# Weight-prefetch ring order and the placement of the ln1 scale and shift rows in the MoE phase

A Trainium2 kernel in Tile, reviewed for correctness before it was run.

## The reference

~~~python
import math
import jax
import jax.numpy as jnp
from jax import lax
import numpy as np
D_MODEL = 1024
BATCH = 1
SEQ = 512
DEPTH = 1
CHUNK = 64
GMLP_GROUPS = 8
GMLP_GROUP_DIM = 64
GMLP_WIDTH = GMLP_GROUPS * GMLP_GROUP_DIM
GMLP_BLOCK = 128
DIFF_HEADS = 8
DIFF_QK_DIM = 64
DIFF_V_DIM = 2 * DIFF_QK_DIM
DIFF_QK_WIDTH = DIFF_HEADS * 2 * DIFF_QK_DIM
DIFF_WIDTH = DIFF_HEADS * DIFF_V_DIM
Q_BLOCK = 128
N_GROUPS = 4
EXPERTS_PER_GROUP = 8
N_EXPERTS = N_GROUPS * EXPERTS_PER_GROUP
EXPERT_TOPK = 2
EXPERT_HIDDEN = 512
DISPATCH_BLOCK = 256
ALPHA = (2.0 * DEPTH) ** 0.25
BETA = (8.0 * DEPTH) ** -0.25
LN_EPS = 1e-5
RMS_EPS = 1e-5
OFF_U = 0
OFF_V = OFF_U + GMLP_WIDTH
OFF_Q = OFF_V + GMLP_WIDTH
OFF_K = OFF_Q + DIFF_QK_WIDTH
OFF_VAL = OFF_K + DIFF_QK_WIDTH
OFF_GA = OFF_VAL + DIFF_WIDTH
OFF_GB = OFF_GA + D_MODEL
IN_WIDTH = OFF_GB + D_MODEL
kernel_name = 'hybrid_gmlp_diffattn_hmoe_deepnorm'
def _layer_norm(x, g, b):
    xf = x.astype(jnp.float32)
    mu = jnp.mean(xf, axis=-1, keepdims=True)
    var = jnp.mean(jnp.square(xf - mu), axis=-1, keepdims=True)
    return ((xf - mu) * lax.rsqrt(var + LN_EPS)).astype(x.dtype) * g + b
def _spatial_gating(u, v, ln_g, ln_b, w_s, b_s):
    B, S, _ = u.shape
    n_blk = S // GMLP_BLOCK
    v = _layer_norm(v, ln_g, ln_b)
    v = v.reshape(B, n_blk, GMLP_BLOCK, GMLP_GROUPS, GMLP_GROUP_DIM)
    chunk_id = jnp.arange(GMLP_BLOCK) // CHUNK
    causal = chunk_id[:, None] >= chunk_id[None, :]
    w = jnp.where(causal[None], w_s, 0)
    mixed = jnp.einsum('gts,bnsgc->bntgc', w, v) + b_s.T[:, :, None]
    return u * mixed.reshape(B, S, GMLP_WIDTH)
def _diff_attention(q, k, v, lam, subln_g, lambda_init):
    B, S = q.shape[0], q.shape[1]
    n_blk = S // Q_BLOCK
    q = jnp.transpose(q * (DIFF_QK_DIM ** -0.5), (0, 2, 3, 1, 4))
    k = jnp.transpose(k, (0, 2, 3, 1, 4))
    v = jnp.transpose(v, (0, 2, 1, 3))
    q_blocks = jnp.moveaxis(q.reshape(B, DIFF_HEADS, 2, n_blk, Q_BLOCK, DIFF_QK_DIM), 3, 0)
    slopes = 2.0 ** (-8.0 * jnp.arange(1, DIFF_HEADS + 1, dtype=jnp.float32) / DIFF_HEADS)
    key_pos = jnp.arange(S)
    lam = lam.astype(jnp.float32)
    def one_block(args):
        q_blk, i = args
        q_pos = i * Q_BLOCK + jnp.arange(Q_BLOCK)
        visible = (key_pos[None, :] // CHUNK) <= (q_pos[:, None] // CHUNK)
        dist = jnp.abs(q_pos[:, None] - key_pos[None, :]).astype(jnp.float32)
        alibi = -slopes[:, None, None] * dist
        s = jnp.einsum('bhcqd,bhckd->bhcqk', q_blk, k).astype(jnp.float32) + alibi[None, :, None]
        s = jnp.where(visible, s, -jnp.inf)
        p = jax.nn.softmax(s, axis=-1)
        a = p[:, :, 0] - lam * p[:, :, 1]
        return jnp.einsum('bhqk,bhkd->bhqd', a.astype(v.dtype), v)
    out = lax.map(one_block, (q_blocks, jnp.arange(n_blk)))
    out = jnp.transpose(out, (1, 0, 3, 2, 4)).reshape(B, S, DIFF_HEADS, DIFF_V_DIM)
    of = out.astype(jnp.float32)
    of = of * lax.rsqrt(jnp.mean(jnp.square(of), axis=-1, keepdims=True) + RMS_EPS)
    out = of.astype(v.dtype) * subln_g * (1.0 - lambda_init)
    return out.reshape(B, S, DIFF_WIDTH)
def _token_mixer(h, layer, w_in, b_in, sg_ln_g, sg_ln_b, sg_w, sg_b, w_branch_a,
                 lam_q1, lam_k1, lam_q2, lam_k2, subln_g, w_branch_b, w_out):
    B, S, _ = h.shape
    def proj(lo, hi):
        return h @ w_in[:, lo:hi] + b_in[lo:hi]
    u = jax.nn.gelu(proj(OFF_U, OFF_V), approximate=False)
    v = jax.nn.gelu(proj(OFF_V, OFF_Q), approximate=False)
    y_a = _spatial_gating(u, v, sg_ln_g, sg_ln_b, sg_w, sg_b) @ w_branch_a
    q = proj(OFF_Q, OFF_K).reshape(B, S, DIFF_HEADS, 2, DIFF_QK_DIM)
    k = proj(OFF_K, OFF_VAL).reshape(B, S, DIFF_HEADS, 2, DIFF_QK_DIM)
    val = proj(OFF_VAL, OFF_GA).reshape(B, S, DIFF_HEADS, DIFF_V_DIM)
    lambda_init = 0.8 - 0.6 * math.exp(-0.3 * layer)
    lam = (jnp.exp(jnp.sum((lam_q1 * lam_k1).astype(jnp.float32)))
           - jnp.exp(jnp.sum((lam_q2 * lam_k2).astype(jnp.float32))) + lambda_init)
    y_b = _diff_attention(q, k, val, lam, subln_g, lambda_init) @ w_branch_b
    g_a = jax.nn.sigmoid(proj(OFF_GA, OFF_GB))
    g_b = jax.nn.sigmoid(proj(OFF_GB, IN_WIDTH))
    return (g_a * y_a + g_b * y_b) @ w_out
def _hier_moe(x, w_group, b_group, w_expert, b_expert, w_gate, w_up, w_down):
    B, S, D = x.shape
    t = x.reshape(B * S, D)
    T = B * S
    g_logits = (t @ w_group).astype(jnp.float32) + b_group.astype(jnp.float32)
    g_sel = jnp.argmax(g_logits, axis=-1)
    g_w = jnp.take_along_axis(jax.nn.softmax(g_logits, axis=-1), g_sel[:, None], axis=-1)
    e_logits = ((t @ w_expert).astype(jnp.float32) + b_expert.astype(jnp.float32))
    e_logits = e_logits.reshape(T, N_GROUPS, EXPERTS_PER_GROUP)
    e_logits = jnp.take_along_axis(e_logits, g_sel[:, None, None], axis=1)[:, 0]
    top_v, top_i = lax.top_k(e_logits, EXPERT_TOPK)
    top_w = jax.nn.softmax(top_v, axis=-1) * g_w
    expert_id = (g_sel[:, None] * EXPERTS_PER_GROUP + top_i).astype(jnp.int32)
    A = T * EXPERT_TOPK
    flat_e = expert_id.reshape(A)
    flat_w = top_w.reshape(A)
    flat_tok = jnp.arange(A, dtype=jnp.int32) // EXPERT_TOPK
    order = jnp.argsort(flat_e)
    sorted_e = flat_e[order]
    counts = jnp.zeros((N_EXPERTS,), jnp.int32).at[flat_e].add(1)
    padded = (counts + DISPATCH_BLOCK - 1) // DISPATCH_BLOCK * DISPATCH_BLOCK
    start = jnp.cumsum(counts) - counts
    pad_end = jnp.cumsum(padded)
    pad_start = pad_end - padded
    dest = pad_start[sorted_e] + jnp.arange(A, dtype=jnp.int32) - start[sorted_e]
    P = A + N_EXPERTS * DISPATCH_BLOCK
    n_blocks = P // DISPATCH_BLOCK
    slot_tok = jnp.zeros((P,), jnp.int32).at[dest].set(flat_tok[order])
    slot_w = jnp.zeros((P,), jnp.float32).at[dest].set(flat_w[order])
    block_start = jnp.arange(n_blocks, dtype=jnp.int32) * DISPATCH_BLOCK
    block_e = jnp.minimum(jnp.searchsorted(pad_end, block_start, side='right'), N_EXPERTS - 1)
    def expert_block(args):
        tok, wgt, e = args
        xb = t[tok]
        hb = jax.nn.silu(xb @ w_gate[e]) * (xb @ w_up[e])
        return (hb @ w_down[e]) * wgt[:, None].astype(xb.dtype)
    out = lax.map(expert_block, (slot_tok.reshape(n_blocks, DISPATCH_BLOCK),
                                 slot_w.reshape(n_blocks, DISPATCH_BLOCK), block_e))
    y = jnp.zeros_like(t).at[slot_tok].add(out.reshape(P, D))
    return y.reshape(B, S, D)
def setup_inputs(seed: int = 0) -> dict:
    key = jax.random.key(seed)
    ks = jax.random.split(key, 32)
    L = DEPTH
    def nrm(k, shape, scale):
        return jax.random.normal(k, shape, jnp.float32) * scale
    col_scale = np.ones((IN_WIDTH,), np.float32)
    col_scale[OFF_VAL:OFF_GA] = BETA
    return {
        'x': nrm(ks[0], (BATCH, SEQ, D_MODEL), 1.0),
        'w_in': nrm(ks[1], (L, D_MODEL, IN_WIDTH), D_MODEL ** -0.5) * jnp.asarray(col_scale),
        'b_in': nrm(ks[2], (L, IN_WIDTH), 0.01),
        'sg_ln_g': 1.0 + nrm(ks[3], (L, GMLP_WIDTH), 0.05),
        'sg_ln_b': nrm(ks[4], (L, GMLP_WIDTH), 0.01),
        'sg_w': nrm(ks[5], (L, GMLP_GROUPS, GMLP_BLOCK, GMLP_BLOCK), GMLP_BLOCK ** -0.5),
        'sg_b': 1.0 + nrm(ks[6], (L, GMLP_GROUPS, GMLP_BLOCK), 0.1),
        'w_branch_a': nrm(ks[7], (L, GMLP_WIDTH, D_MODEL), BETA * GMLP_WIDTH ** -0.5),
        'lam_q1': nrm(ks[8], (L, DIFF_QK_DIM), 0.1),
        'lam_k1': nrm(ks[9], (L, DIFF_QK_DIM), 0.1),
        'lam_q2': nrm(ks[10], (L, DIFF_QK_DIM), 0.1),
        'lam_k2': nrm(ks[11], (L, DIFF_QK_DIM), 0.1),
        'subln_g': 1.0 + nrm(ks[12], (L, DIFF_V_DIM), 0.05),
        'w_branch_b': nrm(ks[13], (L, DIFF_WIDTH, D_MODEL), BETA * DIFF_WIDTH ** -0.5),
        'w_out': nrm(ks[14], (L, D_MODEL, D_MODEL), BETA * D_MODEL ** -0.5),
        'ln1_g': 1.0 + nrm(ks[15], (L, D_MODEL), 0.05),
        'ln1_b': nrm(ks[16], (L, D_MODEL), 0.01),
        'w_group': nrm(ks[17], (L, D_MODEL, N_GROUPS), D_MODEL ** -0.5),
        'b_group': nrm(ks[18], (L, N_GROUPS), 0.01),
        'w_expert': nrm(ks[19], (L, D_MODEL, N_EXPERTS), D_MODEL ** -0.5),
        'b_expert': nrm(ks[20], (L, N_EXPERTS), 0.01),
        'w_gate': nrm(ks[21], (L, N_EXPERTS, D_MODEL, EXPERT_HIDDEN), D_MODEL ** -0.5),
        'w_up': nrm(ks[22], (L, N_EXPERTS, D_MODEL, EXPERT_HIDDEN), D_MODEL ** -0.5),
        'w_down': nrm(ks[23], (L, N_EXPERTS, EXPERT_HIDDEN, D_MODEL), BETA * EXPERT_HIDDEN ** -0.5),
        'ln2_g': 1.0 + nrm(ks[24], (L, D_MODEL), 0.05),
        'ln2_b': nrm(ks[25], (L, D_MODEL), 0.01),
    }
def reference(x, w_in, b_in, sg_ln_g, sg_ln_b, sg_w, sg_b, w_branch_a,
              lam_q1, lam_k1, lam_q2, lam_k2, subln_g, w_branch_b, w_out,
              ln1_g, ln1_b, w_group, b_group, w_expert, b_expert,
              w_gate, w_up, w_down, ln2_g, ln2_b):
    h = x
    for layer in range(DEPTH):
        mix = _token_mixer(h, layer, w_in[layer], b_in[layer], sg_ln_g[layer], sg_ln_b[layer],
                           sg_w[layer], sg_b[layer], w_branch_a[layer],
                           lam_q1[layer], lam_k1[layer], lam_q2[layer], lam_k2[layer],
                           subln_g[layer], w_branch_b[layer], w_out[layer])
        h = _layer_norm(ALPHA * h + mix, ln1_g[layer], ln1_b[layer])
        ffn = _hier_moe(h, w_group[layer], b_group[layer], w_expert[layer], b_expert[layer],
                        w_gate[layer], w_up[layer], w_down[layer])
        h = _layer_norm(ALPHA * h + ffn, ln2_g[layer], ln2_b[layer])
    return h
_drawn_inputs = setup_inputs
def setup_inputs(seed=0):
    import zlib
    import numpy as np
    out = dict(_drawn_inputs(seed))
    spreads = {}
    factors = {'b_in': 3.443,
     'sg_ln_g': 8.0,
     'sg_ln_b': 8.0,
     'sg_b': 3.427,
     'lam_q1': 2.839,
     'lam_k1': 8.0,
     'lam_q2': 8.0,
     'subln_g': 5.12,
     'ln1_b': 3.901,
     'b_group': 5.622,
     'b_expert': 6.095,
     'ln2_b': 5.621}
    for name, (base, spread) in spreads.items():
        noise = np.random.default_rng([zlib.crc32(name.encode()), seed]).standard_normal(out[name].shape)
        drawn = base * np.exp(spread * noise) if base else spread * noise
        out[name] = jnp.asarray(drawn.astype(out[name].dtype))
    for name, factor in factors.items():
        out[name] = (out[name] * factor).astype(out[name].dtype)
    return out
~~~

## The kernel before

This version passed the check below.

Parts that the change does not touch are left out, as marked.

~~~python
import math
from contextlib import ExitStack
import concourse.bass as bass
import concourse.tile as tile
from concourse import mybir
from concourse.bass import ds
from concourse._compat import with_exitstack
F32 = mybir.dt.float32
F32R = mybir.dt.float32r
BF = mybir.dt.bfloat16
F16 = mybir.dt.float16
I32 = mybir.dt.int32
U32 = mybir.dt.uint32
AF = mybir.ActivationFunctionType
OP = mybir.AluOpType
AX = mybir.AxisListType.X
PS = bass.MemoryType.PSUM
T = 512
D = 1024
NT = 4
HEADS = 8
E = 32
FF = 512
CAP = 64
ALPHA = 2.0 ** 0.25
LAM_INIT = 0.8 - 0.6 * math.exp(-0.3 * 0)
EPS = 1e-5
BIG = 1e30
OVERFLOW_AFTER = 12
HSCALE, WSCALE = 2.0 ** 10, 2.0 ** 14
SCRATCH = 1024
OFF_Q, OFF_K, OFF_VAL, OFF_GA, OFF_GB = 1024, 2048, 3072, 4096, 5120
def dram(ap, offset, dims):
    return bass.AP(tensor=ap.tensor, offset=ap.offset + offset, ap=dims)
@with_exitstack
def hybrid_block(ctx: ExitStack, tc: tile.TileContext, x, w_in, b_in, sg_ln_g, sg_ln_b, sg_w, sg_b,
# ... lines 37 to 41 left out
    V, S, G, P = nc.vector, nc.scalar, nc.gpsimd, nc.tensor
    psum = ctx.enter_context(tc.tile_pool(name="psum", bufs=1, space=PS))
    def bank(tag):
        return psum.tile([128, 512], F32, name="ps_" + tag, tag=tag, bufs=4)
# ... lines 46 to 48 left out
    const = ctx.enter_context(tc.tile_pool(name="const", bufs=1, side="left"))
    ident = const.tile([128, 128], F32, name="ident")
# ... lines 51 to 53 left out
    eps_c = const.tile([128, 1], F32, name="eps_c")
    G.memset(eps_c, EPS)
    def bcast(pool, src, off, n, name, **kw):
        t = pool.tile([128, n], F32, name=name, **kw)
        G.dma_start(t, dram(src, off, [[0, 128], [1, n]]))
        return t
    RS = const.tile([128, NT, E], F32, name="RS")
    O1 = const.tile([128, NT, E], F32, name="O1")
    Wm = const.tile([128, NT, E], F32, name="Wm")
    def mkpool(stack, name, side):
        return stack.enter_context(tc.tile_pool(name=name, bufs=1, side=side, reuse_waits="tile"))
    big = mkpool(ctx, "big", "right")
    def slot(tag, dtype=F32, shape=(128, 4, 512)):
# ... lines 67 to 77 left out
        return pool.tile(list(shape), dtype, name="s" + tag, tag=tag)
    g1 = ExitStack()
    gp1 = mkpool(g1, "gp1", "left")
    idle = gp1.tile([128, 256], BF, name="idle")
    V.memset(idle, 0.0)
    def warm_up(n):
        pw = bank("w")
        for i in range(n):
            P.matmul(pw[:, :256], lhsT=idle[:, :128], rhs=idle, start=True, stop=True)
    def split(src, hi, lo):
        S.copy(hi, src)
        V.tensor_sub(lo, src, hi.bitcast(F32))
# ... lines 90 to 92 left out
    def wload(parts):
        raw = big.tile([128, 2, 512], F32, name="wraw", tag="raw", bufs=2)
# ... lines 95 to 98 left out
        return raw
    def wsplit(raw, nsplit=3):
        w = slot(f"W{wcount[0] % nsplit}", F32R, [128, 2] + list(raw.shape[1:]))
        wcount[0] += 1
# ... lines 103 to 108 left out
    for i in range(2):
        big.tile([128, 2, 512], F32, name="wraw", tag="raw", bufs=2)
    W_ = [slot(f"W{i}", F32R) for i in range(3)]
    X = [slot(f"X{i}", F32R) for i in range(4)]
    O = [slot(f"O{i}") for i in range(4)]
# ... lines 114 to 124 left out
    uu = gp1.tile([128, NT, 512], F32, name="uu")
    vv = gp1.tile([128, NT, 512], F32, name="vv")
    strip = gp1.tile([128, 2, 32], F32, name="strip")
# ... lines 128 to 134 left out
    dist = qp.tile([128, 512], F32, name="dist")
# ... lines 136 to 138 left out
    aT = [(ap.tile([128, n], F32R, name=f"aTh{g}"), ap.tile([128, n], F32R, name=f"aTl{g}"))
# ... lines 140 to 142 left out
    brow = gp1.tile([49, 128], F32, name="brow")
    G.dma_start(brow[0:48, :], dram(b_in, 0, [[128, 48], [1, 128]]))
    G.dma_start(brow[48:49, :], subln_g)
    bcol = const.tile([128, 49], F32, name="bcol")
    sub8 = const.tile([128, 1], F32, name="sub8")
# ... lines 148 to 152 left out
    lam = const.tile([128, 1], F32, name="lam")
    lbuf = ap.tile([128, 512], F32, name="lbuf", tag="e30")
# ... lines 155 to 172 left out
    def unit_load(i):
# ... lines 174 to 176 left out
        if isinstance(parts, int):
            u, k4 = divmod(parts, 8)
            uraw[i] = big.tile([128, 4, 256], F32, name="wraw", tag="raw", bufs=2)
# ... lines 180 to 260 left out
    def take_qk(u, c, ps):
        h = 2 * u + c % 2
        if c < 2:
            qk[h] = [qp.tile([128, 2, T], F32R, name="QS", bufs=3), qp.tile([128, 2, T], F32R, name="K1", bufs=3),
                     qp.tile([128, T], F32R, name="kl", bufs=3)]
        QS, K1, kl = qk[h]
        hi = qp.tile([128, T], F32R, name="qh" if c < 2 else "kh", bufs=2)
        lo = qp.tile([128, T], F32R, name="ql", bufs=2) if c < 2 else kl
# ... lines 269 to 279 left out
    def project_v(u):
        vh = qp.tile([128, NT, 256], F32R, name="vh", bufs=2)
        vl = qp.tile([128, NT, 256], F32R, name="vl", bufs=2)
        bv = bcast(qp, b_in, OFF_VAL + u * 256, 256, "bval")
        raw = [bank("acc") for _ in range(2)]
        for k4 in range(2):
            hi, lo = unit(6 * u + 4 + k4)
            for t in range(NT):
# ... lines 288 to 295 left out
                if k4 == 1 and t % 2:
                    t2 = t // 2
                    vf = qp.tile([128, 2, 256], F32, name="vf", bufs=1)
# ... lines 299 to 304 left out
    def head_bias(h):
        if h < HEADS:
            biases[h] = ap.tile([128, 512], F32, name="bias", tag="bias")
            G.tensor_scalar(biases[h], dist, -8.0 * 2.0 ** -(h + 1), None, op0=OP.mult)
    o32 = []
    def head_steps(base, h, QS, K1, kl, vh, vl, at_once=False):
        ee, small = {}, {}
        def begin():
            small.update({n: ap.tile([128, 8], F32, name=n, bufs=2) for n in ("nmx", "sm", "ra")})
        def scores(qt):
# ... lines 315 to 322 left out
            ee[qt] = [ap.tile([128, nk], F32, name=f"e{qt}{c}", tag=f"e{qt}{c}") for c in range(2)]
# ... lines 324 to 385 left out
    def mean_squares(o32):
        pm = bank("w")
        for r in range(2):
            sq = [ap.tile([128, T], F32, name="sq", tag=tag) for tag in ("e30", "e31", "bias", "sq")]
# ... lines 390 to 395 left out
    def sublayer_norm(o32, pm):
        hw = gp.tile([128, 2, HEADS, 128], F32, name="hw")
        hsel = gp.tile([128, HEADS, 128], F32R, name="hsel")
        rms = gp.tile([128, T], F32R, name="rms")
        rinv = gp.tile([128, 2, T], F32, name="rinv")
        low = gp.tile([128, 2], F32, name="low")
        G.iota(hw[:, 0].rearrange("p (r c) n -> p r c n", r=2), pattern=[[1, 2], [32, 4], [0, 128]], base=0,
               channel_multiplier=-1, allow_small_or_imprecise_dtypes=True)
        V.tensor_scalar(hw[:, 1], hw[:, 0], -16.0, None, op0=OP.is_equal)
        V.scalar_tensor_tensor(hsel, hw[:, 0], 0.0, hw[:, 1], op0=OP.is_equal, op1=OP.add)
        G.memset(low[:, 0:1], -1.0)
        G.memset(low[:, 1:2], 1.0)
# ... lines 408 to 413 left out
        S.activation(rinv[:, 1], rms.bitcast(F32), AF.Copy, scale=low[:, 0:1])
        V.scalar_tensor_tensor(rms, rinv[:, 0], low[:, 1:2], rinv[:, 1], op0=OP.mult, op1=OP.add)
        on = []
        for h in range(HEADS):
            pb = bank("w")
            P.matmul(pb, lhsT=hsel[:, h], rhs=rms, start=True, stop=True)
            on.append(gp.tile([128, T], F32, name="on", bufs=2))
# ... lines 421 to 438 left out
    def project_uv(part, dst, manual):
# ... lines 440 to 451 left out
        for t in range(NT):
            V.tensor_tensor(dst[:, t], acc[t], buv, op=OP.add)
            S.activation(dst[:, t], dst[:, t], AF.Gelu)
    ms = []
# ... lines 456 to 465 left out
    Z = [slot(f"Z{i}", F32R) for i in range(2)]
# ... lines 467 to 477 left out
    bsr = gp.tile([8, 128], F32, name="bsr")
# ... lines 479 to 481 left out
    bs = gp.tile([128, 8], F32, name="bs")
    V.tensor_copy(bs, pb[:, :8])
    wsr = gp.tile([128, 8, 128], F32, name="wsr")
# ... lines 485 to 487 left out
    for g in range(2):
# ... lines 489 to 491 left out
        th = gp.tile([128, 4, 128], F32R, name=f"wsh{g}")
        tl = gp.tile([128, 4, 128], F32R, name=f"wsl{g}")
        split(pt.rearrange("p (a b) -> p a b", a=4), th, tl)
        wsT.append((th, tl))
    vvh = gp.tile([128, NT, 512], F32R, name="vvh")
    vvl = gp.tile([128, NT, 512], F32R, name="vvl")
    def norm_stats(pool, src, nchunk, name):
        st = pool.tile([128, nchunk, 6], F32, name=name + "st", bufs=2)
        for i in range(nchunk):
            V.bn_stats(st[:, i], src[:, i * 512:(i + 1) * 512])
        return norm_finish(pool, st, name)
    def norm_finish(pool, st, name):
        mv = pool.tile([128, 2], F32, name=name + "mv", bufs=2)
        V.bn_aggr(mv, st)
        rstd = pool.tile([128, 1], F32, name=name + "rstd", bufs=2)
        S.activation(rstd, mv[:, 1:2], AF.Sqrt, bias=eps_c)
        V.reciprocal(rstd, rstd)
        return mv[:, 0:1], rstd
    for t in range(NT):
        mean, rstd = norm_stats(gp, vv[:, t], 1, "sg")
        V.scalar_tensor_tensor(vv[:, t], vv[:, t], mean, sgg, op0=OP.subtract, op1=OP.mult)
        V.scalar_tensor_tensor(vv[:, t], vv[:, t], rstd, sgb, op0=OP.mult, op1=OP.add)
        split(vv[:, t], vvh[:, t], vvl[:, t])
    for g in range(8):
# ... lines 516 to 518 left out
        mm3(po, wsT[g // 4][0][:, g % 4], wsT[g // 4][1][:, g % 4], vvh[:, :, gs], vvl[:, :, gs], True, True)
        V.scalar_tensor_tensor(vv[:, :, gs], po, bs[:, g:g + 1], uu[:, :, gs], op0=OP.add, op1=OP.mult)
    for f in range(4):
        pt = bank("w")
# ... lines 523 to 533 left out
    h = [hp.tile([128, D], F32, name=f"h{t}") for t in range(NT)]
    sTp = mkpool(ctx, "sTp", "left")
    S_ = [slot(f"S{i}", F32R) for i in range(4)]
    sT = [(S_[f // 2][:, 2 * (f % 2)], S_[f // 2][:, 2 * (f % 2) + 1]) for f in range(8)]
    slot("E1")
    slot("E2")
    mv = mkpool(ctx, "mv", "left")
    p4 = ExitStack()
    rp0 = mkpool(p4, "rp0", "left")
# ... lines 543 to 546 left out
    def big4(i, name, shape=(128, 2, T)):
        return (rp1 if i else rp0).tile(list(shape), F32, name=name, tag=f"t{i}")
    big4(0, "part")
    LA = rq.tile([128, NT, 40], F32, name="LA")
    M8 = rq.tile([128, NT, 2, 8], F32, name="M8")
    wb = rq.tile([128, NT, E], F32, name="wb")
    gx = rq.tile([128, NT, 8], F32, name="gx")
    gw = rq.tile([128, 3, NT], F32, name="gw")
    G.memset(LA, -BIG)
    ring = ["E0", "E1", "E2", "O0", "O1", "O2", "O3", "Z0", "Z1", "X0", "X1", "X2", "X3", "S0", "S1"]
    chunks, loaded = {}, set()
    def ring_at(i):
        return ring[(i - 2) % len(ring)]
    NP = E // 2
    order = [(p, c) for p in range(NP - 2) for c in range(12)]
    for cs in ((0, 8), (8, 10), (10, 12)):
        order += [(p, c) for p in (NP - 2, NP - 1) for c in range(*cs)]
    where = {pc: i for i, pc in enumerate(order)}
    def chunk_load(dst, i, kk):
        p, c = order[i]
        if c < 8:
            src = dram((w_gate, w_up)[c // 4], (2 * p * D + 256 * (c % 4) + 128 * kk) * FF,
                       [[FF, 128], [D * FF, 2], [1, FF]])
        elif p < NP - 1 or c < 10:
            src = dram(w_down, (2 * p * FF + 256 * (c % 2) + 128 * kk) * D + 512 * ((c - 8) // 2),
                       [[D, 128], [FF * D, 2], [1, 512]])
        else:
            for j in range(2):
                nc.sync.dma_start(dst[:, j].rearrange("p (k c) -> p k c", k=4),
                                  dram(w_down, (2 * p + j) * FF * D + 512 + 256 * (c - 10) + 128 * kk,
                                       [[D, 128], [128 * D, 4], [1, 128]]))
            return
        nc.sync.dma_start(dst, src)
    held = {}
    def halves(tag):
        if tag not in held:
            if tag == "raw":
                held[tag] = [big.tile([128, 2, 512], F32, name="craw", tag="raw", bufs=2) for _ in range(2)]
# ... lines 585 to 589 left out
        return held[tag]
    def load_half(i, kk):
        if (i, kk) not in loaded:
            loaded.add((i, kk))
            if i not in chunks:
                chunks[i] = [None, None]
            if i == 1:
                chunks[i][kk] = halves(("F1", "raw")[kk])[kk]
            else:
                chunks[i][kk] = halves(ring_at(i) if i else "F0")[kk]
            chunk_load(chunks[i][kk], i, kk)
    def load_chunks(i0, i1):
        for i in range(i0, min(i1, 12 * (E // 2))):
            for kk in range(2):
                load_half(i, kk)
    def chunk(p, r, j, k):
        return chunks[where[p, r + k // 2]][k % 2][:, j]
    front = [(w_in, k2 * 256, 6144, OFF_GB, 512) for k2 in range(3, 4)]
    for n in range(2):
# ... lines 609 to 612 left out
        front += [(w_in, k2 * 256, 6144, OFF_GA + n * 512, 512) for k2 in range(4)]
    w_out0 = len(front)
    front += [(w_out, (v % 4) * 256, 1024, (v // 4) * 512, 512) for v in range(8)]
    raws, units = {}, {}
    def front_load(i):
        if i < len(front):
            raws[i] = wload([front[i]])
            c = i - w_out0 + 10
            if 5 <= c < 15:
                load_chunks(c, c + 1)
    def front_split(i):
        if i < len(front):
            v = i - w_out0
            if v >= 5:
                ring.append(f"W{wcount[0] % 3}")
            if v == 7:
                ring[-2:] = ["S2", ring[-2], "S3", ring[-1], "raw"]
            units[i] = wsplit(raws.pop(i))
    def front_unit(i):
        front_split(i + 2)
        front_load(i + 4)
        return units[i]
    desc = const.tile([128, 32], F32, name="desc")
    G.iota(desc, pattern=[[-1, 32]], base=32, channel_multiplier=0, allow_small_or_imprecise_dtypes=True)
    eid = const.tile([128, E], F32, name="eid")
    G.iota(eid, pattern=[[1, E]], base=0, channel_multiplier=0, allow_small_or_imprecise_dtypes=True)
    grp = const.tile([128, E], F32, name="grp")
    G.iota(grp.rearrange("p (g e) -> p g e", g=4), pattern=[[1, 4], [0, 8]], base=0, channel_multiplier=0,
           allow_small_or_imprecise_dtypes=True)
    io1 = const.tile([128, CAP], F32, name="io1")
    G.iota(io1, pattern=[[1, CAP]], base=1, channel_multiplier=0, allow_small_or_imprecise_dtypes=True)
    ones_b = const.tile([128, 128], BF, name="ones_b")
    G.memset(ones_b, 1.0)
    tri = const.tile([128, 128], BF, name="tri")
    G.affine_select(out=tri, in_=ones_b, pattern=[[1, 128]], compare_op=OP.is_gt, fill=0.0, base=0,
                    channel_multiplier=-1)
    sel = const.tile([128, NT, E], BF, name="sel")
    identb = const.tile([128, 128], F16, name="identb")
    V.tensor_copy(identb, ident)
    aux = const.tile([128, NT, E // 2, 8], F16, name="aux")
# ... lines 653 to 656 left out
    wr = rz.tile([128, 8, 72], F32, name="wr")
    G.memset(wr, 0.0)
    nc.sync.dma_start(wr[:, :, 32:36], dram(w_group, 0, [[4, 128], [512, 8], [1, 4]]))
    nc.sync.dma_start(wr[:, :, 0:32], dram(w_expert, 0, [[32, 128], [128 * 32, 8], [1, 32]]))
    tmp = big4(2, "tmp")[:, 0]
    gbr, ones_f, br = tmp[0:16, 0:128], tmp[:, 128:256], tmp[:, 256:292]
    G.dma_start(gbr[0:8], dram(ln1_g, 0, [[128, 8], [1, 128]]))
    G.dma_start(gbr[8:16], dram(ln1_b, 0, [[128, 8], [1, 128]]))
    G.dma_start(br[:, 32:36], dram(b_group, 0, [[0, 128], [1, 4]]))
    G.dma_start(br[:, 0:32], dram(b_expert, 0, [[0, 128], [1, 32]]))
    G.memset(ones_f, 1.0)
    rc_ = rq.tile([128, 36], F32, name="rc")
    gbc = const.tile([128, 3, 8], F32, name="gbc")
# ... lines 670 to 677 left out
    def router_sums():
# ... lines 679 to 682 left out
        wc = wr[:, :, 0:36]
        V.scalar_tensor_tensor(wc, psc[:, None, 0:36].to_broadcast([128, 8, 36]), -1.0 / D, wc, op0=OP.mult, op1=OP.add)
    def fm_product(us, rhs, tag, done=None, between={}):
        acc = [bank(tag) for _ in range(4)]
        for k2, u in enumerate(us):
            hi, lo = u if isinstance(u, tuple) else front_unit(u)
            for c in range(4):
                cs = slice(c * 128, (c + 1) * 128)
                for kk in range(2):
                    k = 2 * k2 + kk
                    mm3(acc[c], hi[:, kk, cs], lo[:, kk, cs], rhs[k][0], rhs[k][1], k == 0, k == len(rhs) - 1)
                if k2 == len(us) - 1 and done:
                    done(c, acc[c])
                if (k2, c) in between:
# ... lines 697 to 732 left out
    with tc.manual_schedule():
        for _ in first:
            pass
        load_chunks(2, 5)
        for t in range(NT):
            nc.sync.dma_start(h[t], x[0, t * 128:(t + 1) * 128, :])
        for _ in branches(1, {}):
            pass
    p3.close()
    rx = mkpool(p4, "rx", "left")
    st1 = [rq.tile([128, 2, 6], F32, name=f"st1{t}") for t in range(NT)]
    warm = const.tile([128, 1], F32, name="warm")
    lgb1 = mv.tile([128, 2, 512], F32, name="lgb1", tag="xh")
    lg = [mv.tile([128, 512], F32, name="lg0", tag="ohT"), lgb1[:, 0]]
    lb = [mv.tile([128, 512], F32, name="lb0", tag="tok1"), lgb1[:, 1]]
    for n in range(2):
        for v, src in ((lg[n], ln1_g), (lb[n], ln1_b)):
            G.dma_start(v, dram(src, n * 512, [[0, 128], [1, 512]]))
            G.tensor_scalar(v, v, ALPHA, None, op0=OP.mult)
    hT0, hT1, hTs = {}, {}, {}
    def out_proj(acc, v, t):
        hi, lo = units[w_out0 + v]
        ts = slice(t * 128, (t + 1) * 128)
        for kk in range(2):
            k = 2 * (v % 4) + kk
            mm3(acc[t], sT[k][0][:, ts], sT[k][1][:, ts], hi[:, kk], lo[:, kk], k == 0, k == 7)
    def residual(acc, n, t):
        hn = h[t][:, n * 512:(n + 1) * 512]
        V.scalar_tensor_tensor(hn, hn, ALPHA, acc[t], op0=OP.mult, op1=OP.add)
    def stats(n, t):
        V.bn_stats(st1[t][:, n], h[t][:, n * 512:(n + 1) * 512])
    def transposes(n, t):
# ... lines 765 to 767 left out
        if n:
            hT = rx.tile([128, 4, 128], F32, name="hT1")
# ... lines 770 to 785 left out
    def choose(t, pl, rstd):
        L, m8, o1 = LA[:, t], M8[:, t], O1[:, t]
        V.scalar_tensor_tensor(L[:, :36], pl[:, :36], rstd, rc_, op0=OP.mult, op1=OP.add)
        if "L" in dbg:
            nc.sync.dma_start(dbg["L"][t], L[:, :36])
        i8 = rq.tile([128, 2, 8], U32, name="i8", bufs=2)
        M = rq.tile([128, E], F32, name="M", bufs=2)
# ... lines 793 to 798 left out
        V.tensor_scalar(o1, eid, i8[:, 1, 0:1], None, op0=OP.is_equal)
        V.scalar_tensor_tensor(sel[:, t], eid, i8[:, 1, 1:2], o1, op0=OP.is_equal, op1=OP.add)
    def rank_mm(t):
        pr = bank("acc")
# ... lines 803 to 806 left out
    def rank(t, pr):
        V.scalar_tensor_tensor(RS[:, t], pr[:, :E], 1.0, sel[:, t], op0=OP.add, op1=OP.mult)
        V.tensor_tensor(oh0[:, t].rearrange("p (e s) -> p e s", e=2), io1[:, None, :].to_broadcast([128, 2, CAP]),
                        RS[:, t, 0:2, None].to_broadcast([128, 2, CAP]), op=OP.is_equal)
    def evacuate(pg, first=False):
        shape = (128, 8, 128)
        xe = big4(0, "xe", shape) if first else mv.tile(list(shape), F32, name="xe", tag="xh")
        for d in (3,4,0,5,1,6,2,7) if first else range(8):
            src = pg[d // 4][:, (d % 4) * 128:(d % 4 + 1) * 128]
            g, b = gbc[:, 0 if first else 1, d:d + 1], gbc[:, 2, d:d + 1]
            if d < 4:
                S.activation(xe[:, d], src, AF.Identity, bias=b, scale=g)
            else:
                V.tensor_scalar(xe[:, d], src, g, b, op0=OP.mult, op1=OP.add)
        return xe
    def gather0_mm(pg, t, ds=range(8)):
# ... lines 823 to 831 left out
    def gate_weights():
        gs, w1, w2 = [gw[:, i] for i in range(3)]
        V.tensor_reduce(gs, gx[:, :, 0:4], axis=AX, op=OP.add)
        ex = gx[:, :, 4]
        V.scalar_tensor_tensor(w1, ex, 1.0, gs, op0=OP.add, op1=OP.mult)
        V.reciprocal(w1, w1)
        V.tensor_mul(w2, w1, ex)
# ... lines 839 to 850 left out
    def aggregate1(t):
        mvs[t] = rq.tile([128, 2], F32, name="l1mv", bufs=2)
        V.bn_aggr(mvs[t], st1[t])
        rstds[t] = rq.tile([128, 1], F32, name="l1rstd", bufs=2)
# ... lines 855 to 857 left out
    def norm1(t):
        nb = rq.tile([128, 1], F32, name="l1nb", bufs=2)
        V.tensor_scalar(nb, mvs[t][:, 0:1], rstds[t], -1.0, op0=OP.mult, op1=OP.mult)
        S.activation(h[t], h[t], AF.Identity, bias=nb, scale=rstds[t])
    with tc.manual_schedule():
        S.activation(warm, eps_c, AF.Sqrt)
        load_chunks(0, 1)
        load_half(1, 0)
        acc0 = [bank("acc") for _ in range(NT)]
        for v in range(4):
# ... lines 868 to 876 left out
            stats(0, t)
        front_split(w_out0 + 7)
        for t in range(NT):
            out_proj(acc1, 5, t)
            hT0[t] = transposes(0, t)
            if t:
                logits0(t - 1)
        load_chunks(15, 17)
        load_half(1, 1)
        load_half(22, 0)
        load_chunks(17, 18)
        pl = {}
        def rank_of(t):
            rank(t, rank_mm(t))
        for t in range(NT):
            out_proj(acc1, 6, t)
            if t:
                hT1[t - 1] = transposes(1, t - 1)
                norm1(t - 1)
# ... lines 896 to 903 left out
            if t == 2:
                oh0 = rx.tile([128, NT, CAP * 2], F32, name="oh0")
# ... lines 906 to 909 left out
            inverse1(t)
        load_chunks(18, 22)
        t = NT - 1
        pg = [bank("w"), bank("w")]
# ... lines 914 to 926 left out
    def gate_up(p, xe, filler=None):
# ... lines 928 to 935 left out
                             rhs=chunk(p, base, j, k), start=k == ks[0], stop=k == ks[-1],
                             skip_group_check=True)
        if p:
            done = where[p, 7] + 1
            load_chunks(done - 8 + AHEAD, done + AHEAD)
        return pg, pu
    with tc.manual_schedule():
        gu = gate_up(0, xe)
        gate_weights()
    AHEAD = len(ring)
    p4.close()
    late3 = mkpool(ctx, "late3", "right")
    slot("E3")
    slot("E4")
    mw = mkpool(ctx, "mw", "left")
    HS = [late3.tile([128, 4, D], F16, name=f"hs{i}", tag=f"E{3 + i}") for i in range(2)]
    hs = {}
    y = h
    for tag in ("ohi", "olo"):
        mw.tile([128, 512], F32, name=tag, tag=tag)
    for i in range(2):
        mw.tile([128, NT, 2, CAP], F16, name="oh", tag="oh", bufs=2)
    def split_h(t):
        hs[t] = [HS[t // 2][:, 2 * (t % 2) + j] for j in range(2)]
        S.activation(hs[t][0], h[t], AF.Copy, scale=HSCALE)
        V.scalar_tensor_tensor(hs[t][1], h[t], HSCALE, hs[t][0], op0=OP.mult, op1=OP.subtract)
    def scale_h(eng, t, n):
        cs = slice(n * 512, (n + 1) * 512)
        eng.tensor_mul(y[t][:, cs], h[t][:, cs], lg[n])
        eng.tensor_add(y[t][:, cs], y[t][:, cs], lb[n])
    def one_hot(p):
        oh = mw.tile([128, NT, 2, CAP], F16, name="oh", tag="oh", bufs=2)
        V.tensor_tensor(oh, io1[:, None, None, :].to_broadcast([128, NT, 2, CAP]),
                        RS[:, :, 2 * p:2 * p + 2, None].to_broadcast([128, NT, 2, CAP]), op=OP.is_equal)
        return oh.rearrange("p t e s -> p t (e s)")
    def gather_mm(pg, ohf, d0, d1):
        for d in range(d0, d1):
            for t in range(NT):
                for j in range(2):
# ... lines 975 to 977 left out
    def slot_info(p, ohf, tag="w"):
# ... lines 979 to 981 left out
        tid = mw.tile([128, 1], F32, name="tid", bufs=2)
        ws = mw.tile([128, 1], F32, name="ws", bufs=2)
        V.tensor_reduce(tid, pi[:, 0:2], axis=AX, op=OP.add)
        V.tensor_reduce(ws[0:64], pi[0:64, 2:5], axis=AX, op=OP.add)
        V.tensor_reduce(ws[64:128], pi[64:128, 5:8], axis=AX, op=OP.add)
        return tid, ws
    def token_hot(tid):
        ohT = mv.tile([128, T], F32R, name="ohT", tag="ohT")
        V.tensor_scalar(ohT, tok1, tid, None, op0=OP.is_equal)
        return ohT
    def glu(pg, pu, scale=1.0 / WSCALE):
        sl = mw.tile([128, FF], F32, name="sl", tag="olo")
# ... lines 994 to 996 left out
    def glu_transpose(sl, tag="w", hT=None):
# ... lines 998 to 1000 left out
        if hT is None:
            hT = mv.tile([128, 4, 128], F32, name="hT", tag="xh")
# ... lines 1003 to 1013 left out
    def down(p, n, hT, ws):
        po = down_mm(p, n, hT)
        oh = mw.tile([128, 512], F32R, name="ohi", tag="ohi")
        ol = mw.tile([128, 512], F32R, name="olo", tag="olo")
        S.activation(oh, po, AF.Copy, scale=ws)
        V.scalar_tensor_tensor(ol, po, ws, oh.bitcast(F32), op0=OP.mult, op1=OP.subtract)
        return oh, ol
    def combine(p, n, ohT, oh, ol):
        pcs = [bank("w") for _ in range(NT)]
        for i, o in enumerate((oh, ol)):
            for t in range(NT):
                P.matmul(pcs[t], lhsT=ohT[:, t * 128:(t + 1) * 128], rhs=o, start=i == 0, stop=i == 1)
        for t in range(NT):
            yn = y[t][:, n * 512:(n + 1) * 512]
            V.tensor_add(yn, yn, pcs[t])
    def overflow():
        mx = nc.values_load(cnti[0:1, E:E + 1], min_val=0, max_val=T)
        with tc.If(mx > CAP):
            wov = O1
            V.scalar_tensor_tensor(wov, RS, float(CAP), Wm, op0=OP.is_gt, op1=OP.mult)
            ecur = mw.tile([128, 1], F32, name="ecur")
            V.memset(ecur, float(E + 1))
            with tc.For_i(0, E, 1) as e:
                V.tensor_scalar(ecur, ecur, -1.0, None, op0=OP.add)
                ce = nc.values_load(cnti[0:1, ds(e, 1)], min_val=0, max_val=T)
                with tc.If(ce > CAP):
                    for t in range(NT):
                        wc = mw.tile([128, 1], F32, name="wc")
                        scr = mw.tile([128, E], F32, name="oscr")
                        V.scalar_tensor_tensor(scr, desc, ecur, wov[:, t], op0=OP.is_equal, op1=OP.mult, accum_out=wc)
                        pgu = [bank("acc"), bank("acc")]
                        for d2 in range(2):
                            hx = mw.tile([128, 4, 128], F32, name="hx", tag="ohi")
# ... lines 1047 to 1052 left out
                            for i in range(4):
                                d = 4 * d2 + i
                                V.tensor_scalar(hx[:, i], pt[:, i * 128:(i + 1) * 128], gbc[:, 1, d:d + 1],
                                                gbc[:, 2, d:d + 1], op0=OP.mult, op1=OP.add)
                            for i in range(4):
                                k = 4 * d2 + i
                                for src, o in ((w_gate, pgu[0]), (w_up, pgu[1])):
                                    for c in range(2):
                                        cs = slice(c * 256, (c + 1) * 256)
                                        w = mw.tile([128, 1, 256], F32, name="ow")
                                        G.dma_start(w, src[0][ds(e, 1), k * 128:(k + 1) * 128, cs]
                                                    .rearrange("o p f -> p o f"))
                                        P.matmul(o[:, cs], lhsT=hx[:, i], rhs=w[:, 0],
                                                 start=k == 0 and c == 0, stop=k == 7, skip_group_check=True)
                        aT = glu_transpose(glu(*pgu, 1.0), hT=mv.tile([128, 4, 128], F32, name="aT", tag="ohT"))
                        for n in range(2):
                            po = bank("acc")
                            for k in range(4):
                                for c in range(2):
                                    cs = slice(n * 512 + c * 256, n * 512 + (c + 1) * 256)
                                    w = mw.tile([128, 1, 256], F32, name="ow")
                                    G.dma_start(w, w_down[0][ds(e, 1), k * 128:(k + 1) * 128, cs]
                                                      .rearrange("o p f -> p o f"))
                                    P.matmul(po[:, c * 256:(c + 1) * 256], lhsT=aT[:, k], rhs=w[:, 0],
                                             start=k == 0 and c == 0, stop=k == 3, skip_group_check=True)
                            yn = y[t][:, n * 512:(n + 1) * 512]
                            V.scalar_tensor_tensor(yn, po, wc, yn, op0=OP.mult, op1=OP.add)
    st2 = [mw.tile([128, 3, 6], F32, name=f"st2{t}") for t in range(NT)]
    ones_r = mw.tile([1, 128], F32R, name="ones_r")
    zero_b = mw.tile([128, 128], BF, name="zero_b")
    cnti = const.tile([1, E + 1], I32, name="cnti")
# ... lines 1084 to 1089 left out
    warm2 = mw.tile([128, 1], F32, name="warm2")
    def ln2_params():
        l2 = halves(ring_at(12 * NP))
        for i, src in enumerate((ln2_g, ln2_b)):
            G.dma_start(l2[i][0:1], dram(src, 0, [[0, 1], [512, 2], [1, 512]]))
        return l2
    def row_parts(row, hi, lo):
# ... lines 1097 to 1102 left out
    def y_banks():
        pc.extend(bank("w") for _ in range(NT))
        return lambda t: P.matmul(pc[t], lhsT=ident, rhs=y[t][:, 512:], start=True, stop=False, skip_group_check=True)
    def pair(p, gu, ohf, nxt):
        tid, ws = slot_info(p, ohf)
        sl = glu(*gu)
        pg = [bank("acc"), bank("acc")]
        gather_mm(pg, nxt, 0, 2)
        hT = glu_transpose(sl)
        if p == 0:
            for t in range(1, NT):
                scale_h(V, t, 0)
        ohT = token_hot(tid)
        gather_mm(pg, nxt, 2, 4)
        o0 = down(p, 0, hT, ws)
        gather_mm(pg, nxt, 4, 6)
        combine(p, 0, ohT, *o0)
        o1 = down(p, 1, hT, ws)
        load_chunks(12 * p + 8 + AHEAD, 12 * (p + 1) + AHEAD)
        gather_mm(pg, nxt, 6, 8)
        xe = evacuate(pg)
        combine(p, 1, ohT, *o1)
        if p == 0:
            counts()
        nx2 = one_hot(p + 2) if p + 2 < NP else None
        if p != OVERFLOW_AFTER:
            gu = gate_up(p + 1, xe, y_banks() if p == NP - 3 else None)
        return gu, nxt, nx2, xe
    def last_pairs(gu, ohf, nxt):
        G.memset(ones_r.bitcast(F32), 1.0)
        G.memset(zero_b, 0.0)
# ... lines 1134 to 1145 left out
        for j in range(4):
            places = (ov[pp[j // 2], 0][j % 2], ov[pp[j // 2], 1][j % 2]) if j < 3 else (hot[:, 2], hot[:, 3])
            parts[j] = row_parts(l2[j // 2][0:1, j % 2], *[v[0:1] for v in places])
        ohT, ws, hT = {}, {}, {}
        def expand(p, gu, ohf, filler=()):
            tid, ws[p] = slot_info(p, ohf, "acc")
            sl = glu(*gu)
            for f in filler[:1]:
# ... lines 1154 to 1156 left out
            for f in filler[1:]:
                f()
            ohT[p] = hot[:, i]
            V.tensor_scalar(ohT[p], tok1, tid, None, op0=OP.is_equal)
        def split_out(p, n, po, cs):
            oh, ol = [v[:, cs] for v in ov[p, n]]
            S.activation(oh, po[:, cs], AF.Copy, scale=ws[p])
            V.scalar_tensor_tensor(ol, po[:, cs], ws[p], oh.bitcast(F32), op0=OP.mult, op1=OP.subtract)
        pg = []
        def gather_half(d):
# ... lines 1167 to 1180 left out
        def combine0(p, ts):
            for t in ts:
                p0 = bank("acc")
                for h in range(2):
                    P.matmul(p0, lhsT=ohT[p][:, t * 128:(t + 1) * 128], rhs=ov[p, 0][h], start=h == 0, stop=h == 1)
                V.tensor_add(y[t][:, 0:512], y[t][:, 0:512], p0)
        def combine1(p, cs, hs=range(2), stop=False):
            for h in hs:
                for t in range(NT):
                    P.matmul(pc[t][:, cs], lhsT=ohT[p][:, t * 128:(t + 1) * 128], rhs=ov[p, 1][h][:, cs],
                             start=False, stop=stop and h == 1, skip_group_check=True)
        def columns(po, m):
            p = pp[1]
            cs = slice(m * 128, (m + 1) * 128)
            for k in range(4):
                for j in range(2):
                    P.matmul(po[j * 64:(j + 1) * 64, cs], lhsT=hT[p][:, k, j * 64:(j + 1) * 64],
                             rhs=chunks[where[p, 10 + m // 2]][m % 2][:, j, k * 128:(k + 1) * 128],
                             start=k == 0 and m % 2 == 0, stop=k == 3, skip_group_check=True)
# ... lines 1200 to 1227 left out
    def finish(l2, shift, combine_rest):
        mv2 = mw.tile([128, NT, 2], F32, name="mv2")
        sc = mw.tile([128, NT, 2], F32, name="sc")
# ... lines 1231 to 1247 left out
        def store(t, n):
            cs = slice(n * 512, (n + 1) * 512)
            nc.sync.dma_start(out[0, t * 128:(t + 1) * 128, cs], y[t][:, cs])
        def first_pool(t):
            yn = y[t][:, 0:512]
# ... lines 1253 to 1255 left out
        def first_dve(t):
            yn = y[t][:, 0:512]
            V.scalar_tensor_tensor(yn, yn, mv2[:, t, 0:1], l2[0][:, 0], op0=OP.subtract, op1=OP.mult)
            V.scalar_tensor_tensor(yn, yn, sc[:, t, 0:1], l2[1][:, 0], op0=OP.mult, op1=OP.add)
        def second(t):
            S.copy(y[t][:, 512:], pz[t])
        def second_dve(t):
            V.scalar_tensor_tensor(y[t][:, 512:], z[:, t], sc[:, t, 0:1], pz[t], op0=OP.mult, op1=OP.add)
        def keep_warm(n):
            for i in range(n):
# ... lines 1266 to 1268 left out
                   w=second_dve, x=lambda t: store(t, 1), y=lambda t: store(t, 0))
        for t in range(2):
            spread(shift, pz[t], skip_group_check=True)
        combine_rest()
        for t in range(2, NT):
            spread(shift, pz[t], skip_group_check=True)
        for op in 'k7 s0 q0 s1 q1 z0 r0 d0 o0 p0 z1 r1 d1 o1 c0 x0 k5 s2 q2 s3 q3 p1 c1 x1 y0 z2 r2 d2 z3 r3 d3 v2 y2 c2 x2 v3 y3 y1 c3 x3'.split():
            ops[op[0]](int(op[1:]))
    with tc.manual_schedule():
        load_chunks(0, AHEAD + 8)
        ohf = one_hot(0)
        for t in range(NT):
            split_h(t)
        nxt = one_hot(1)
        for t in range(3):
            scale_h(G, t, 1)
        for t in range(3, NT):
            scale_h(V, t, 1)
        for t in range(1):
            scale_h(V, t, 0)
        tok1 = mv.tile([128, T], F32, name="tok1", tag="tok1")
        G.iota(tok1, pattern=[[1, T]], base=1, channel_multiplier=0, allow_small_or_imprecise_dtypes=True)
        for p in range(OVERFLOW_AFTER + 1):
            gu, ohf, nxt, xe = pair(p, gu, ohf, nxt)
    if "RS" in dbg:
        nc.sync.dma_start(dbg["RS"], RS)
        nc.sync.dma_start(dbg["Wm"], Wm)
    overflow()
    with tc.manual_schedule():
# ... lines 1298 to 1301 left out
_INS = ['x', 'w_in', 'b_in', 'sg_ln_g', 'sg_ln_b', 'sg_w', 'sg_b', 'w_branch_a', 'lam_q1', 'lam_k1', 'lam_q2',
        'lam_k2', 'subln_g', 'w_branch_b', 'w_out', 'ln1_g', 'ln1_b', 'w_group', 'b_group', 'w_expert', 'b_expert',
        'w_gate', 'w_up', 'w_down', 'ln2_g', 'ln2_b']
_OUTS = [((1, 512, 1024), 'float32')]
def kernel(**inputs):
# ... lines 1307 to 1311 left out
    for name in _INS:
        a = _np.ascontiguousarray(inputs[name])
        arrays[f"in_{name}_dram"] = a
        args.append(nc.dram_tensor(f"in_{name}_dram", a.shape, mybir.dt.from_np(a.dtype), kind="ExternalInput").ap())
    for i, (shape, dtype) in enumerate(_OUTS):
        dt = mybir.dt.from_np(_np.dtype(dtype))
        args.append(nc.dram_tensor(f"out_{i}_dram", shape, dt, kind="ExternalOutput").ap())
    with tile.TileContext(nc) as tc:
        hybrid_block(tc, *args)
    r = _run(nc, [arrays], core_ids=[0])
    got = tuple(r.results[0][f"out_{i}_dram"] for i in range(len(_OUTS)))
    return got[0]
~~~

## The change

The ln1 gain and bias rows move out of `mv` into the two `raw` staging buffers, which are idle until the expert-weight ring needs them. `raw` therefore leaves the first round of the ring and joins it from chunk 22 on, after `X0`, with the lookahead kept at 21. The ALPHA multiplication is folded into two fused `scalar_tensor_tensor` operations. All residual scaling moves into pair 0 on the vector engine, which takes work off GpSimd and off the start of the pair loop.

~~~diff
--- before.py
+++ after.py
@@ -552,12 +552,15 @@
     wb = rq.tile([128, NT, E], F32, name="wb")
     gx = rq.tile([128, NT, 8], F32, name="gx")
     gw = rq.tile([128, 3, NT], F32, name="gw")
     G.memset(LA, -BIG)
+    AHEAD = 21
     ring = ["E0", "E1", "E2", "O0", "O1", "O2", "O3", "Z0", "Z1", "X0", "X1", "X2", "X3", "S0", "S1"]
     chunks, loaded = {}, set()
     def ring_at(i):
-        return ring[(i - 2) % len(ring)]
+        if i < 22:
+            return ring[i - 2]
+        return (ring[:10] + ["raw"] + ring[10:])[(i - 22) % AHEAD]
     NP = E // 2
     order = [(p, c) for p in range(NP - 2) for c in range(12)]
     for cs in ((0, 8), (8, 10), (10, 12)):
         order += [(p, c) for p in (NP - 2, NP - 1) for c in range(*cs)]
@@ -625,9 +628,9 @@
             v = i - w_out0
             if v >= 5:
                 ring.append(f"W{wcount[0] % 3}")
             if v == 7:
-                ring[-2:] = ["S2", ring[-2], "S3", ring[-1], "raw"]
+                ring[-2:] = ["S2", ring[-2], "S3", ring[-1]]
             units[i] = wsplit(raws.pop(i))
     def front_unit(i):
         front_split(i + 2)
         front_load(i + 4)
@@ -741,15 +744,13 @@
     p3.close()
     rx = mkpool(p4, "rx", "left")
     st1 = [rq.tile([128, 2, 6], F32, name=f"st1{t}") for t in range(NT)]
     warm = const.tile([128, 1], F32, name="warm")
-    lgb1 = mv.tile([128, 2, 512], F32, name="lgb1", tag="xh")
-    lg = [mv.tile([128, 512], F32, name="lg0", tag="ohT"), lgb1[:, 0]]
-    lb = [mv.tile([128, 512], F32, name="lb0", tag="tok1"), lgb1[:, 1]]
-    for n in range(2):
-        for v, src in ((lg[n], ln1_g), (lb[n], ln1_b)):
-            G.dma_start(v, dram(src, n * 512, [[0, 128], [1, 512]]))
-            G.tensor_scalar(v, v, ALPHA, None, op0=OP.mult)
+    lgb = {}
+    def load_lgb(n):
+        lgb[n] = halves("raw")[n]
+        for i, src in enumerate((ln1_g, ln1_b)):
+            G.dma_start(lgb[n][:, i], dram(src, n * 512, [[0, 128], [1, 512]]))
     hT0, hT1, hTs = {}, {}, {}
     def out_proj(acc, v, t):
         hi, lo = units[w_out0 + v]
         ts = slice(t * 128, (t + 1) * 128)
@@ -882,9 +883,9 @@
             if t:
                 logits0(t - 1)
         load_chunks(15, 17)
         load_half(1, 1)
-        load_half(22, 0)
+        load_lgb(0)
         load_chunks(17, 18)
         pl = {}
         def rank_of(t):
             rank(t, rank_mm(t))
@@ -941,9 +942,9 @@
         return pg, pu
     with tc.manual_schedule():
         gu = gate_up(0, xe)
         gate_weights()
-    AHEAD = len(ring)
+    assert len(ring) + 1 == AHEAD
     p4.close()
     late3 = mkpool(ctx, "late3", "right")
     slot("E3")
     slot("E4")
@@ -958,12 +959,13 @@
     def split_h(t):
         hs[t] = [HS[t // 2][:, 2 * (t % 2) + j] for j in range(2)]
         S.activation(hs[t][0], h[t], AF.Copy, scale=HSCALE)
         V.scalar_tensor_tensor(hs[t][1], h[t], HSCALE, hs[t][0], op0=OP.mult, op1=OP.subtract)
+    load_lgb(1)
     def scale_h(eng, t, n):
         cs = slice(n * 512, (n + 1) * 512)
-        eng.tensor_mul(y[t][:, cs], h[t][:, cs], lg[n])
-        eng.tensor_add(y[t][:, cs], y[t][:, cs], lb[n])
+        eng.scalar_tensor_tensor(y[t][:, cs], h[t][:, cs], ALPHA, lgb[n][:, 0], op0=OP.mult, op1=OP.mult)
+        eng.scalar_tensor_tensor(y[t][:, cs], lgb[n][:, 1], ALPHA, y[t][:, cs], op0=OP.mult, op1=OP.add)
     def one_hot(p):
         oh = mw.tile([128, NT, 2, CAP], F16, name="oh", tag="oh", bufs=2)
         V.tensor_tensor(oh, io1[:, None, None, :].to_broadcast([128, NT, 2, CAP]),
                         RS[:, :, 2 * p:2 * p + 2, None].to_broadcast([128, NT, 2, CAP]), op=OP.is_equal)
@@ -1108,20 +1110,23 @@
         sl = glu(*gu)
         pg = [bank("acc"), bank("acc")]
         gather_mm(pg, nxt, 0, 2)
         hT = glu_transpose(sl)
+        ohT = token_hot(tid)
         if p == 0:
-            for t in range(1, NT):
+            for t in range(NT):
                 scale_h(V, t, 0)
-        ohT = token_hot(tid)
         gather_mm(pg, nxt, 2, 4)
         o0 = down(p, 0, hT, ws)
         gather_mm(pg, nxt, 4, 6)
         combine(p, 0, ohT, *o0)
         o1 = down(p, 1, hT, ws)
-        load_chunks(12 * p + 8 + AHEAD, 12 * (p + 1) + AHEAD)
+        load_chunks(12 * p + 7 + AHEAD, 12 * (p + 1) + AHEAD)
         gather_mm(pg, nxt, 6, 8)
         xe = evacuate(pg)
+        if p == 0:
+            for t in range(NT):
+                scale_h(V, t, 1)
         combine(p, 1, ohT, *o1)
         if p == 0:
             counts()
         nx2 = one_hot(p + 2) if p + 2 < NP else None
@@ -1274,19 +1279,13 @@
             spread(shift, pz[t], skip_group_check=True)
         for op in 'k7 s0 q0 s1 q1 z0 r0 d0 o0 p0 z1 r1 d1 o1 c0 x0 k5 s2 q2 s3 q3 p1 c1 x1 y0 z2 r2 d2 z3 r3 d3 v2 y2 c2 x2 v3 y3 y1 c3 x3'.split():
             ops[op[0]](int(op[1:]))
     with tc.manual_schedule():
-        load_chunks(0, AHEAD + 8)
+        load_chunks(0, AHEAD + 7)
         ohf = one_hot(0)
         for t in range(NT):
             split_h(t)
         nxt = one_hot(1)
-        for t in range(3):
-            scale_h(G, t, 1)
-        for t in range(3, NT):
-            scale_h(V, t, 1)
-        for t in range(1):
-            scale_h(V, t, 0)
         tok1 = mv.tile([128, T], F32, name="tok1", tag="tok1")
         G.iota(tok1, pattern=[[1, T]], base=1, channel_multiplier=0, allow_small_or_imprecise_dtypes=True)
         for p in range(OVERFLOW_AFTER + 1):
             gu, ohf, nxt, xe = pair(p, gu, ohf, nxt)
~~~

## The check

The check is the build for the chip, then a run in the instruction-level simulator with its race detector on. The run must end, and the outputs must be finite and agree with the reference within bounds. The ways it can end:

A. it passes
B. a data race: two accesses to the same memory (SBUF, PSUM or DRAM) that nothing orders, a PSUM bank conflict among them
C. a semaphore race: a wait that different increments can meet, or an increment or clear that is not ordered with a wait and can change what the wait sees
D. deadlock or hang: instructions wait on each other for ever, whether the build finds the cycle, the simulator stops, or the run times out
E. NaN or inf turns up in an output or on the way
F. wrong values: finite, but they differ from the reference by more than the check allows
G. a read of memory that was never written or still holds another tile's data, or an access out of bounds
H. the build refuses the kernel: no space, an operand or instruction that the hardware rules do not allow, or a check of the builder such as low-precision accumulation
I. the chip stops the program with an error

## The review, before the run

**Ring arithmetic.** After `front_split`, `ring` has 15 + 3 + 2 = 20 names, so `assert len(ring) + 1 == AHEAD` holds.
- Chunks 2..21 take `ring[0..19]`.
- From chunk 22 the list is `ring[:10] + ["raw"] + ring[10:]`. Chunks 22..31 reuse the slots of chunks 2..11, chunk 32 takes `raw`, and chunks 33..42 reuse those of 12..21.
- From chunk 43 the reuse distance is 21.

**Loads against consumption.**
- `load_chunks(0, AHEAD + 7)` ends at chunk 27, in chunk 7's slot, which `gate_up(0, xe)` has already read. Safe.
- In pair 0, `load_chunks(12 * p + 7 + AHEAD, 12 * (p + 1) + AHEAD)` is `range(28, 33)`. Chunks 28..31 reuse 8..11, whose readers, both `down` calls, come earlier. Safe.
- `gate_up(1)` loads 33..40 over 12..19 after their matmuls. Safe.
- For later pairs the extra first index is already in `loaded`.
- `ring_at(12 * NP)` resolves to `E2`, the slot of chunk 171, by the same distance of 21.

**Who owns `raw`.** `halves("raw")` caches two `[128, 2, 512]` tiles, and every user shares them.
- `raw[1]` first holds half of chunk 1, which `gate_up(0)` reads. `load_lgb(1)` then overwrites it, and Tile orders that write after the matmuls.
- `raw[0]` receives `load_lgb(0)`, where `load_half(22, 0)` used to be. Its first write still follows that of `raw[1]`.
- Chunk 32 later fills both.

**`lgb[0]`.** Its readers are the `scale_h(V, t, 0)` calls in pair 0. They are issued before `load_chunks(28, 33)`, so the DMA of chunk 32 half 0 waits for them. Safe.

**`lgb[1]`, the place that deserves the least trust.** The order in pair 0 is:
1. `o1 = down(p, 1, hT, ws)`
2. `load_chunks(12 * p + 7 + AHEAD, 12 * (p + 1) + AHEAD)`, which includes chunk 32
3. `gather_mm(pg, nxt, 6, 8)` and `xe = evacuate(pg)`
4. `scale_h(V, t, 1)` for all t

For chunk 32, `(32 - 22) % 21 = 10`, which is `"raw"`. `load_half(32, 1)` therefore writes `halves("raw")[1]`, the same tile object as `lgb[1]`. At that point nothing has read `lgb[1]`, because the earlier `scale_h(..., 1)` calls before the pair loop were deleted. Tile follows issue order: the chunk DMA comes after the `load_lgb(1)` DMA, and the vector reads come after the chunk DMA.

Chunk 32 is pair 2, c = 8. `lgb[1][:, 0]` thus holds `w_down` of expert 4, rows 128..255, columns 0..511, and `lgb[1][:, 1]` holds the same region of expert 5. `scale_h` computes `h * ALPHA * w4 + ALPHA * w5` where it should compute `ALPHA * (h * g + b)`.

The gain is near 1. The `w_down` entries have a standard deviation of about 0.595 / sqrt(512) = 0.026, so the residual in columns 512..1023 is almost lost for every token. The final normalisation spans all 1024 columns, so the first half is wrong too. The error is far beyond any rounding tolerance.

**Why nothing stops earlier.** One tile object is written and then read, and both accesses are ordered by semaphores, so the race detector has nothing to report. The bytes were written and belong to the live tile, so there is no uninitialised or stale-tile read. The weights are finite. There is no cycle: chunk 32 waits on work that comes earlier in code order, such as the vector reads and DMAs on `raw`, and the later vector reads wait on that DMA and on other earlier work.

**Other checks.** The fused operands are matching 512-column F32 SBUF slices with an immediate scalar. `split_h` reads `h` before any `scale_h` changes it through `y = h`. Each half is scaled before its own `combine`. The `mv` tags keep their largest shapes. Moving `token_hot` earlier is harmless, because `tok1` is already written and `lg0` and `lb0` no longer hold the `ohT` and `tok1` slots of `mv`.

Chances: A 5%, B 2%, C 1%, D 3%, E 1%, F 84%, G 2%, H 2%, I 0%.

Forecast: F.

## The result

The version gave wrong values.

~~~text
output 0 (1, 512, 1024): relative error 7.580e-01 (under 2e-2 is asked for); farthest at (0, 152, 580): 0.016201846301555634 for -4.953952789306641
~~~

## The repair

A later version passed the same check. Against the failing version:

~~~diff
--- before.py
+++ after.py
@@ -1114,24 +1114,25 @@
         ohT = token_hot(tid)
         if p == 0:
             for t in range(NT):
                 scale_h(V, t, 0)
         gather_mm(pg, nxt, 2, 4)
         o0 = down(p, 0, hT, ws)
         gather_mm(pg, nxt, 4, 6)
         combine(p, 0, ohT, *o0)
         o1 = down(p, 1, hT, ws)
-        load_chunks(12 * p + 7 + AHEAD, 12 * (p + 1) + AHEAD)
+        load_chunks(12 * p + 7 + AHEAD, 12 * (p + 1) + AHEAD - (p == 0))
         gather_mm(pg, nxt, 6, 8)
         xe = evacuate(pg)
         if p == 0:
             for t in range(NT):
                 scale_h(V, t, 1)
+            load_chunks(11 + AHEAD, 12 + AHEAD)
         combine(p, 1, ohT, *o1)
         if p == 0:
             counts()
         nx2 = one_hot(p + 2) if p + 2 < NP else None
         if p != OVERFLOW_AFTER:
             gu = gate_up(p + 1, xe, y_banks() if p == NP - 3 else None)
         return gu, nxt, nx2, xe
     def last_pairs(gu, ohf, nxt):
         G.memset(ones_r.bitcast(F32), 1.0)
~~~

## Which parts matter

Each of these was run through the same check:

- only the part of the repair at lines 1129 to 1129 (from `combine(p, 1, ohT, *o1)`) of the failing version: gave wrong values, as before

## Why

**The fault.** Two lines of `pair` stand in the wrong order for p = 0. `load_chunks(12 * p + 7 + AHEAD, 12 * (p + 1) + AHEAD)` comes first, and the new loop over `scale_h(V, t, 1)` comes after `xe = evacuate(pg)`.

With `AHEAD = 21` the load is `range(28, 33)`. For chunk 32, `ring_at` computes (32 - 22) % 21 = 10, and entry 10 of `ring[:10] + ["raw"] + ring[10:]` is `"raw"`. `load_half(32, 1)` therefore writes `halves("raw")[1]`.

`load_lgb(1)` had stored the ln1 gain and bias of columns 512..1023 in that same object, through `lgb[n] = halves("raw")[n]`. `halves` caches its tiles in `held`, so this is one live tile with two meanings. No later allocation is involved.

**The order of events.**
1. `load_lgb(1)` fills `raw[1]` with gain and bias.
2. In pair 0 the load of chunk 32 overwrites it. `order[32]` is pair 2, c = 8, so half 1 holds `w_down` rows 128..255, columns 0..511, of experts 4 and 5.
3. `scale_h(V, t, 1)` reads `lgb[1]` and multiplies by weights where it should multiply by the gain. It then adds weights where it should add the bias.

The dependencies follow the code order, so each access is ordered and every byte read was written. That is why the run ends with finite values and no race.

**The arithmetic.** `w_down` has a spread of about 0.595 / sqrt(512) = 0.026, while the gain is near 1. The residual in columns 512..1023 nearly vanishes. The reported worst place, column 580, lies there: 0.0162 for -4.954.

The last normalisation spans all 1024 columns. With half the row almost gone its deviation falls by about sqrt(2), so the other half grows by about 1.41. If the expert output is ignored, the relative error is about sqrt((0.41² + 1) / 2) = 0.76, close to the reported 0.758.

`lgb[0]` shares the fate of `raw[0]` but escapes harm. Its readers, `scale_h(V, t, 0)`, stand before the load in `pair`.

**The repair.**
- `- (p == 0)` shortens the first load to `range(28, 32)`, so chunk 32 is no longer written before the bias and gain are read. This removes the fault.
- `load_chunks(11 + AHEAD, 12 + AHEAD)` loads chunk 32 after the `scale_h(V, t, 1)` loop. The DMA now has to wait for those reads.

The second line alone was run and gave wrong values as before. The code explains why: chunk 32 was already in `loaded`, so `load_half` does nothing the second time.

The first line alone was not run. By reading, nothing would then load chunk 32: `gate_up(1)` loads `range(33, 41)` and pair 1 loads `range(40, 45)`. Pair 2 needs `chunks[32]`, so the lookup should fail while the kernel is built. The two lines belong together, the first as the cure and the second to supply the chunk it drops.

The repair cures the wrong order and does not merely silence the check. The fused form of `scale_h`, the `token_hot` move and the ring arithmetic stay unchanged in the version that passed, so none of them is a fault by itself.

**Not settled.** No run dumps `lgb[1]` at the time of the read. The replacement by weights is deduced from the indices, the size and place of the error, and the repair.

## On a chip

It would do the same harm on a chip: the weight DMA is ordered before the vector reads by the dependencies that the code order creates, so the residual would be scaled with expert weights and the output would be wrong with no error. This rests on the code alone.

## The review in hindsight

The review named the fault and the letter. The deciding step was to evaluate `ring_at` for the one chunk that lands in the slot lent to other data, "For chunk 32, `(32 - 22) % 21 = 10`, which is `"raw"`", and then to place that load against the readers of each half separately.

Treating `lgb[0]` and `lgb[1]` apart mattered. The same load is harmless for one, because its readers come before it, and fatal for the other.

The review also worked out why no race or stale-tile report would come first: `halves` returns one cached tile, so a write followed by a read in code order looks like ordinary use. Its prediction of a nearly lost residual in columns 512..1023 agrees with the reported column 580. No step of the argument was contradicted by the result.

## What to carry to other kernels

When a buffer of a prefetch ring is lent to other data, find the first ring index that falls on it after the loan begins, find the call that loads that index, and check that every reader of the lent data is issued before that call. Do this for each half or sub-tile, because here one half was safe and the other was not. Where, under Tile, one cached tile object serves both uses, the dependencies follow code order, so a load placed too early shows as wrong values (finite if the loaded data is) and not as a race. When a load is delayed past the readers, also take it out of the earlier range: with a guard like `loaded`, adding the late call alone leaves the early load in place, and the run of that part still gave wrong values.
